# A change to a kernel

A Trainium2 kernel in Tile. Each change is traced through the code before it is run; then its result is given, and at the end why.

## The inputs

From the reference program:

~~~python
D_MODEL = 1024
BATCH = 1
SEQ = 1024
DEPTH = 1
N_META = 16
HEAD_DIM = 64
ATTN_HEADS = (D_MODEL // 2) // HEAD_DIM
KV_HEADS = 2
GQA_GROUP = ATTN_HEADS // KV_HEADS
ATTN_WIDTH = ATTN_HEADS * HEAD_DIM
KV_WIDTH = KV_HEADS * HEAD_DIM
LRU_WIDTH = D_MODEL // 2
LRU_BLOCKS = 8
LRU_BLOCK = LRU_WIDTH // LRU_BLOCKS
LRU_C = 8.0
CONV_WIDTH = 4
WINDOW = 128
BLOCK = 128
PAD = BLOCK - N_META
MIX_WIDTH = ATTN_WIDTH + LRU_WIDTH
IN_WIDTH = ATTN_WIDTH + 2 * KV_WIDTH + 2 * LRU_WIDTH
D_FF = 4 * D_MODEL
EPS = 1e-6
NEG = -1e30
kernel_name = "hymba_griffin_swa_sink_hybrid"
_drawn_inputs = setup_inputs
def setup_inputs(seed: int = 0) -> dict:
    key = jax.random.key(seed)
    ks = jax.random.split(key, 20)
    f32 = jnp.float32
    def nrm(k, shape, scale):
        return jax.random.normal(k, shape, f32) * scale
    u = jax.random.uniform(ks[10], (DEPTH, LRU_WIDTH), f32, 0.9, 0.999)
    a0 = u ** (1.0 / LRU_C)
    lru_lambda = jnp.log(a0) - jnp.log1p(-a0)
    return {
        "x": nrm(ks[0], (BATCH, SEQ, D_MODEL), 1.0),
        "meta_tokens": nrm(ks[1], (N_META, D_MODEL), 1.0),
        "g_pre_mix": 1.0 + nrm(ks[2], (DEPTH, D_MODEL), 0.05),
        "w_in": nrm(ks[3], (DEPTH, D_MODEL, IN_WIDTH), D_MODEL ** -0.5),
        "conv_w": nrm(ks[4], (DEPTH, CONV_WIDTH, LRU_WIDTH), CONV_WIDTH ** -0.5),
        "conv_b": nrm(ks[5], (DEPTH, LRU_WIDTH), 0.01),
        "w_a": nrm(ks[6], (DEPTH, LRU_BLOCKS, LRU_BLOCK, LRU_BLOCK), LRU_BLOCK ** -0.5),
        "b_a": nrm(ks[7], (DEPTH, LRU_WIDTH), 0.01),
        "w_x": nrm(ks[8], (DEPTH, LRU_BLOCKS, LRU_BLOCK, LRU_BLOCK), LRU_BLOCK ** -0.5),
        "b_x": nrm(ks[9], (DEPTH, LRU_WIDTH), 0.01),
        "lru_lambda": lru_lambda,
        "attn_sinks": nrm(ks[11], (DEPTH, ATTN_HEADS), 0.5),
        "w_out": nrm(ks[12], (DEPTH, MIX_WIDTH, D_MODEL), MIX_WIDTH ** -0.5),
        "g_post_mix": 1.0 + nrm(ks[13], (DEPTH, D_MODEL), 0.05),
        "g_pre_ffn": 1.0 + nrm(ks[14], (DEPTH, D_MODEL), 0.05),
        "w_ff1": nrm(ks[15], (DEPTH, D_MODEL, D_FF), D_MODEL ** -0.5),
        "w_ff2": nrm(ks[16], (DEPTH, D_FF, D_MODEL), D_FF ** -0.5),
        "g_post_ffn": 1.0 + nrm(ks[17], (DEPTH, D_MODEL), 0.05),
    }
def setup_inputs(seed=0):
    import zlib
    import numpy as np
    out = dict(_drawn_inputs(seed))
    spreads = {}
    factors = {'b_a': 33.567, 'b_x': 25.66, 'attn_sinks': 8.0}
    for name, (base, spread) in spreads.items():
        noise = np.random.default_rng([zlib.crc32(name.encode()), seed]).standard_normal(out[name].shape)
        drawn = base * np.exp(spread * noise) if base else spread * noise
        out[name] = __import__('jax').numpy.asarray(drawn.astype(out[name].dtype))
    for name, factor in factors.items():
        out[name] = (out[name] * factor).astype(out[name].dtype)
    return out
~~~

## The kernel

This version passes the check below. Parts that the changes do not touch are left out, as marked.

~~~python
import math
from contextlib import ExitStack, contextmanager
import concourse.bass as bass
import concourse.tile as tile
from concourse import mybir
from concourse.masks import make_identity
from concourse._compat import with_exitstack
F32 = mybir.dt.float32
F32R = mybir.dt.float32r
AF = mybir.ActivationFunctionType
ALU = mybir.AluOpType
PSUM = bass.MemoryType.PSUM
DRAM = bass.MemoryType.DRAM
P = 128
D = 1024
KC = D // P
T = 1024
NMETA = 16
TT = T + NMETA
HD = 64
NPAIR = 4
NLRU = 4
DFF = 4096
NFF = DFF // P
EPS = 1e-6
NEG = -1e30
FILL_LAG = 1000
Q_COL, K_COL, V_COL, X_COL, Y_COL = 0, 512, 640, 768, 1280
# ... lines 29 to 35 left out
):
# ... lines 37 to 39 left out
    const = ctx.enter_context(tc.tile_pool(name="const", bufs=1))
    small = ctx.enter_context(tc.tile_pool(name="small", bufs=4))
    slab = ctx.enter_context(tc.tile_pool(name="slab", bufs=1))
    ps = ctx.enter_context(tc.tile_pool(name="ps", bufs=2, space=PSUM))
    dpool = ctx.enter_context(tc.tile_pool(name="dpool", bufs=1, space=DRAM))
    bufs = {"raw": 2, "ws": 4, "a": 16, "b": 17, "c": 8, "d": 4, "e": 2}
    uid = [0]
    def slot(tag, shape, dt=F32):
        uid[0] += 1
        return slab.tile(shape, dt, tag=tag, name=f"{tag}{uid[0]}", bufs=bufs[tag])
    def pair(tag, shape):
        return slot(tag, shape, F32R), slot(tag, shape, F32R)
    def bank(tag, shape=(P, 512)):
        uid[0] += 1
        return ps.tile(list(shape), F32, tag=tag, name=f"ps_{tag}{uid[0]}")
    def f32(ap):
        return ap.bitcast(F32)
    @contextmanager
    def deferred(n):
        tc.cur_priority += n
        yield
        tc.cur_priority -= n
    last_lut = [None]
    def lut(*args, **kwargs):
        ins = nc.scalar.activation(*args, **kwargs).ins
        if last_lut[0] is not None:
            tc.add_manual_dep(
                ins, last_lut[0],
                mybir.DependencyInfo(
                    mybir.DependencyClass.NoSync, mybir.DependencyReason.DATA
                ),
                reason="lut",
            )
        last_lut[0] = ins.name
        return ins
    def split(hi, lo, src, eng=None):
        if eng is None:
            nc.scalar.copy(hi, src)
        else:
            eng.tensor_copy(hi, src)
        low = nc.vector.tensor_tensor(lo, src, f32(hi), op=ALU.subtract).ins
        mark[0] = low.name
        return low
    mark = [None]
    def behind(name, *inss):
        for ins in inss:
            tc.add_manual_dep(
                ins, name,
                mybir.DependencyInfo(
                    mybir.DependencyClass.NoSync, mybir.DependencyReason.DATA
                ),
                reason="order",
            )
    def split_scaled(hi, lo, src, scale):
        high = nc.scalar.activation(hi, src, AF.Copy, scale=scale).ins
        low = nc.vector.scalar_tensor_tensor(
            lo, src, scale, f32(hi), op0=ALU.mult, op1=ALU.subtract
        ).ins
        return high, low
    def mm3(dst, lhs, rhs, start, stop):
        (lh, ll), (rh, rl) = lhs, rhs
        nc.tensor.matmul(dst, lh, rh, start=start, stop=False, skip_group_check=True)
        nc.tensor.matmul(dst, lh, rl, start=False, stop=False, skip_group_check=True)
        last_mm[0] = nc.tensor.matmul(
            dst, ll, rh, start=False, stop=stop, skip_group_check=True
        ).ins.name
    last_mm = [None]
    ident = const.tile([P, P], F32, name="ident")
    make_identity(nc, ident)
    meta_t = slot("d", [NMETA, D])
    nc.sync.dma_start(meta_t, meta_tokens)
    xt = []
    def load_x(i):
        t_ = slot("c", [P, D])
        nc.sync.dma_start(t_, x[i * P : (i + 1) * P, :])
        xt.append(t_)
# ... lines 116 to 120 left out
    gcol = const.tile([P, 16], F32, name="gcol")
# ... lines 122 to 125 left out
    half_pow = const.tile([P, 1], F32, name="half_pow")
    nc.gpsimd.memset(half_pow, -0.5)
    def rstd_of(ssq_parts, n=P):
        ms = small.tile([P, 1], F32, name="ms", tag="ms")
        if len(ssq_parts) == 1:
            nc.gpsimd.tensor_scalar(ms[:n], ssq_parts[0], EPS, None, op0=ALU.add)
        else:
            nc.vector.scalar_tensor_tensor(
                ms[:n], ssq_parts[0], EPS, ssq_parts[1], op0=ALU.add, op1=ALU.add
            )
        rs = small.tile([P, 1], F32, name="rs", tag="rs")
# ... lines 137 to 141 left out
    eps_col = const.tile([P, 1], F32, name="eps_col")
    def load_root(ins):
        nc.gpsimd.memset(eps_col, EPS)
        root = small.tile([P, 1], F32, name="root", tag="root")
        behind(ins.name, lut(root, eps_col, AF.Sqrt))
    def root_rstd(ssq, bias, n=P):
        sd = small.tile([P, 1], F32, name="sd", tag="sd")
        lut(sd[:n], ssq, AF.Sqrt, bias=bias)
        rs = small.tile([P, 1], F32, name="rs", tag="rs")
        nc.vector.reciprocal(rs[:n], sd[:n])
        return rs[:n]
    def load_cols(cols, tag="ws"):
        raw = slot("raw", [P, KC, P])
# ... lines 155 to 165 left out
    def w_q(j):
        return load_cols(
            [((w_in, Q_COL + HD * j), HD), ((w_in, Q_COL + HD * (j + 4)), HD)]
        )
    def w_x_chunk(c):
        return load_cols([((w_in, X_COL + P * c), P)])
    def w_y_chunk(c):
        return load_cols([((w_in, Y_COL + P * c), P)])
    u = [pair("a", [P, TT]) for _ in range(KC)]
    RMS_SC = 1.0 / math.sqrt(D)
    def norm_rows(src, n, link=False):
        xn = slot("d", [P, D])
        ssq = small.tile([P, 1], F32, name="ssq", tag="ssq")
        ins = nc.scalar.activation(
            xn[:n], src, AF.Square, scale=RMS_SC, accum_out=ssq[:n]
        ).ins
# ... lines 182 to 184 left out
        ins = nc.vector.tensor_scalar(xn[:n], src, rs, None, op0=ALU.mult).ins
# ... lines 186 to 188 left out
    def project(w, pieces, sink):
        wh, wl = w
        for t0, n in pieces:
            acc = bank("acc")
            for kc in range(KC):
                uh, ul = u[kc]
                mm3(
                    acc[:, :n], (wh[:, kc, :], wl[:, kc, :]),
                    (uh[:, t0 : t0 + n], ul[:, t0 : t0 + n]),
                    kc == 0, kc == KC - 1,
                )
            sink(acc[:, :n], t0, n)
    def part(acc, w, piece, k, last=2):
        t0, n = piece
        for kc in range(KC):
            last_mm[0] = nc.tensor.matmul(
                acc[:, :n], w[k // 2][:, kc, :], u[kc][k % 2][:, t0 : t0 + n],
                start=k == 0 and kc == 0, stop=k == last and kc == KC - 1,
                skip_group_check=True,
            ).ins.name
    ALL = [(0, 272), (272, 256), (528, 256), (784, 256)]
# ... lines 210 to 212 left out
    HALF = (slice(0, HD), slice(HD, P))
# ... lines 214 to 217 left out
    km = const.tile([P, 4, P], F32R, name="km")
    vm = const.tile([P, 2, P], F32R, name="vm")
    nc.vector.tensor_copy(km.rearrange("p a b -> p (a b)"), zero)
    flip = [0]
    def normed(b):
        rows = [(meta_t, NMETA)] if b == 0 else []
        rows += [(xt[2 * b], P), (xt[2 * b + 1], P)]
        return [(norm_rows(s[:m], m), m) for s, m in rows]
    last = [None, None]
    def chained(e, ins):
        if last[e] is not None:
            behind(last[e], ins)
        last[e] = ins.name
    def high_w(raw, tag="ws"):
        hi, lo = pair(tag, [P, KC, P])
        chained(0, nc.scalar.copy(hi, raw).ins)
        return hi, lo
    def low_w(w, raw):
        chained(1, nc.vector.tensor_tensor(w[1], raw, f32(w[0]), op=ALU.subtract).ins)
    def transposed(b, xn, after=None):
        t0, n = ALL[b]
        for kc in range(KC):
            flip[0] += 1
            pt = bank(("pt", "o", "s")[flip[0] % 3])
            o = 0
            for s, m in xn:
# ... lines 244 to 246 left out
                if after:
                    behind(after, ins.ins)
                o += m
            uh, ul = u[kc]
            high = split_scaled(
                uh[:, t0 : t0 + n], ul[:, t0 : t0 + n], pt[:, :n],
                g_mix_col[:, kc : kc + 1],
            )
# ... lines 255 to 257 left out
    def fetch(cols, tag="raw"):
        raw = slot(tag, [P, KC, P])
        o = 0
        for lo, n in cols:
            nc.sync.dma_start(
                raw[:, :, o : o + n],
                w_in[:, lo : lo + n].rearrange("(k p) c -> p k c", p=P),
            )
            o += n
        return raw
    def split_w(raw, tag="ws"):
        hi, lo_ = pair(tag, [P, KC, P])
        split(hi, lo_, raw)
        return hi, lo_
# ... lines 272 to 287 left out
    nsink = const.tile([P, 8], F32, name="nsink")
# ... lines 289 to 301 left out
    def high_k(hh, src):
        return [nc.scalar.copy(hh[h][HALF[h]], src[HALF[h]]).ins for h in range(2)]
    def low_k(hh, lo, src):
        return [
            nc.vector.tensor_tensor(
                lo[h][HALF[h]], src[HALF[h]], f32(hh[h][HALF[h]]), op=ALU.subtract
            ).ins
            for h in range(2)
        ]
    def sink_k(acc, t0, n):
        o = NMETA if t0 == 0 else 0
        c = slice(t0 + o - NMETA, t0 - NMETA + n)
        parts = [([khh[0][:, c], khh[1][:, c]], [kl[0][:, c], kl[1][:, c]], acc[:, o:])]
        if o:
            m, mk = slice(0, NMETA), slice(P - NMETA, P)
            parts.append(
                ([km[:, 0, mk], km[:, 1, mk]], [km[:, 2, mk], km[:, 3, mk]], acc[:, m])
# ... lines 319 to 324 left out
        if o:
            for e in range(2):
                for ins in ops[e]:
                    chained(e, ins)
    def sink_v(acc, t0, n):
        ins = nc.scalar.copy(vt[:, t0 : t0 + n], acc).ins
        if t0 == 0:
            chained(0, ins)
    def new_q():
        q = pair("b", [P, T])
        def sink_q(acc, t0, n):
            c = slice(t0 - NMETA, t0 - NMETA + n)
            for h in range(2):
                r = HALF[h]
                nc.scalar.activation(q[h][r, c], acc[r], AF.Copy, scale=-(HD ** -0.5))
            for h in range(2):
                r, o = HALF[h], HALF[1 - h]
                nc.vector.scalar_tensor_tensor(
                    q[h][o, c], acc[r], -(HD ** -0.5), f32(q[h][r, c]),
                    op0=ALU.mult, op1=ALU.subtract,
                )
        return q, sink_q
    def new_x(tag="d"):
        xr = slot(tag, [P, TT])
        def sink_x(acc, t0, n):
            nc.scalar.copy(xr[:, t0 : t0 + n], acc)
        return xr, sink_x
    done = [None, None]
    q0, sink_q0 = new_q()
    xr0, sink_x0 = new_x("c")
    for b in range(4):
        if b:
            transposed(b, xn if b == 1 else normed(b), done[b])
        piece = ALL[b]
        if b == 0:
            acc = [bank("acc"), bank("acc")]
            for a, w in zip(acc, (wk, wv)):
                part(a, w, piece, 0)
                part(a, w, piece, 1)
            xn = [(norm_rows(xt[2], P, True), P)]
            part(acc[0], wk, piece, 2)
            sink_k(acc[0][:, : piece[1]], *piece)
            xn.append((norm_rows(xt[3], P, True), P))
            part(acc[1], wv, piece, 2)
            sink_v(acc[1][:, : piece[1]], *piece)
            wx = high_w(rx)
            low_w(wx, rx)
            for w, (t0, n), sink in ((wq, (16, 256), sink_q0), (wx, piece, sink_x0)):
                acc = bank("acc")
                for k in range(3):
                    part(acc, w, (t0, n), k)
                sink(acc[:, :n], t0, n)
            done.append(last_mm[0])
            continue
        project(wk, [piece], sink_k)
        project(wv, [piece], sink_v)
        project(wq, [piece], sink_q0)
        project(wx, [piece], sink_x0)
        done.append(last_mm[0])
    for h in range(2):
        r, o, m = HALF[h], HALF[1 - h], slice(P - NMETA, P)
        nc.gpsimd.dma_start(f32(khh[h][o]), f32(khh[h][r]))
        nc.gpsimd.dma_start(f32(km[o, h, m]), f32(km[r, h, m]))
    prm = const.tile([P, NLRU, 8], F32, name="prm")
    pp = bank("o")
    for c in range(NLRU):
        nc.tensor.transpose(
            pp[:, c * 8 : (c + 1) * 8], prm_r[:, c * P : (c + 1) * P], ident[:8, :8]
        )
    nc.vector.tensor_copy(prm.rearrange("p a b -> p (a b)"), pp[:, :32])
    nc.vector.tensor_scalar(nsink, nsink, -1.0, None, op0=ALU.mult)
    above = const.tile([P, P], F32, name="above")
    nc.gpsimd.memset(above, 1.0)
    nc.gpsimd.affine_select(
        out=above, in_=above, pattern=[[1, P]], compare_op=ALU.is_gt, fill=0.0, base=0,
        channel_multiplier=-1,
    )
    above_i = above.bitcast(mybir.dt.int32)
    far = const.tile([P, P - NMETA], F32, name="far")
    nc.gpsimd.memset(far, -NEG)
    lam = prm[:, :, 7]
    sm = [const.tile([P, NLRU], F32, name=f"sm{i}") for i in range(5)]
    base_e = const.tile([P, NLRU], F32, name="base_e")
    nc.vector.memset(base_e, math.e)
    nabs, ee, sv, s2, acc4 = sm
    nc.vector.scalar_tensor_tensor(nabs, lam, -1.0, lam, op0=ALU.mult, op1=ALU.min)
    nc.gpsimd.tensor_tensor(ee, base_e, nabs, op=ALU.pow)
    nc.vector.tensor_scalar(sv, ee, 2.0, None, op0=ALU.add)
    nc.vector.reciprocal(sv, sv)
    nc.vector.tensor_tensor(sv, sv, ee, op=ALU.mult)
    nc.vector.tensor_tensor(s2, sv, sv, op=ALU.mult)
    nc.vector.tensor_scalar(acc4, s2, 1.0 / 15, 1.0 / 13, op0=ALU.mult, op1=ALU.add)
    for k in (11, 9, 7, 5, 3, 1):
        nc.vector.tensor_tensor(acc4, acc4, s2, op=ALU.mult)
        nc.vector.tensor_scalar(acc4, acc4, 1.0 / k, None, op0=ALU.add)
    nc.vector.tensor_tensor(acc4, acc4, sv, op=ALU.mult)
    nc.vector.tensor_scalar(sv, lam, -1.0, 0.0, op0=ALU.mult, op1=ALU.max)
    nc.vector.scalar_tensor_tensor(sv, acc4, 2.0, sv, op0=ALU.mult, op1=ALU.add)
    m8sp = const.tile([P, NLRU], F32, name="m8sp")
    m4sp = const.tile([P, NLRU], F32, name="m4sp")
    nc.vector.tensor_scalar(m8sp, sv, -8.0, None, op0=ALU.mult)
    nc.vector.tensor_scalar(m4sp, sv, -4.0, None, op0=ALU.mult)
    def put_v(dst, src):
        for h in range(2):
            hi, lo = dst[h][..., HALF[h]], dst[h][..., HALF[1 - h]]
            split(hi, lo, src[..., HALF[h]])
    vmt = const.tile([P, P], F32, name="vmt")
    nc.gpsimd.memset(vmt, 0.0)
    nc.gpsimd.tensor_copy(vmt[:, P - NMETA :], vt[:, :NMETA])
    pv = bank("o")
    nc.tensor.transpose(pv[:, :P], vmt, ident)
    put_v([vm[:, 0, :], vm[:, 1, :]], pv[:, :P])
    for b in range(2):
        pv = bank("pt", (P, 4, P))
        for i in range(4):
            o = NMETA + (4 * b + i) * P
            nc.tensor.transpose(pv[:, i, :], vt[:, o : o + P], ident)
        put_v([vk[0][:, 4 * b : 4 * b + 4, :], vk[1][:, 4 * b : 4 * b + 4, :]], pv)
    at = [[None] * 4 for _ in range(2)]
    def at_pair(cp):
        for half in range(2):
            at[half][cp] = pair("b", [P, 2, 512])
    def scores(j, half, q):
        sn = slot("c", [P, 2, 4, P + 1])
        negm = small.tile([P, 2, 4], F32, name="negm", tag="negm")
        den = small.tile([P, 2, 4], F32, name="den", tag="den")
        rden = small.tile([P, 2, 4], F32, name="rden", tag="rden")
        for h in range(2):
            nc.gpsimd.tensor_copy(
                sn[:, h, :, P], nsink[:, j + 4 * h : j + 4 * h + 1].to_broadcast([P, 4])
            )
        for h in range(2):
            for bp in range(2):
                sp_ = bank("s", (P, 2, 256))
                def qk(dst, b, hi, lo):
                    c = slice(b * P, (b + 1) * P)
                    nc.tensor.matmul(
                        dst, q[h][:, c], hi, start=True, stop=False,
                        skip_group_check=True,
                    )
                    nc.tensor.matmul(
                        dst, q[h][:, c], lo, start=False, stop=True,
                        skip_group_check=True,
                    )
                for i in range(2):
                    b = 4 * half + 2 * bp + i
                    if b == 0:
                        qk(sp_[:, i, 0:P], b, km[:, h, :], km[:, 2 + h, :])
                        qk(sp_[:, i, P:256], b, khh[h][:, 0:P], kl[h][:, 0:P])
                    else:
                        c = slice((b - 1) * P, (b + 1) * P)
                        qk(sp_[:, i, :], b, khh[h][:, c], kl[h][:, c])
                s_ = sn[:, h, 2 * bp : 2 * bp + 2, 0:P]
                nc.scalar.copy(s_, sp_[:, :, P:256])
                nc.vector.copy_predicated(
                    s_, above_i.rearrange("p (a b) -> p a b", a=1).to_broadcast([P, 2, P]),
                    sp_[:, :, 0:P],
                )
                if half == 0 and bp == 0:
                    w = slice(0, P - NMETA)
                    nc.vector.copy_predicated(sn[:, h, 0, w], above_i[:, w], far)
            nc.vector.tensor_reduce(
                negm[:, h, :], sn[:, h], axis=mybir.AxisListType.X, op=ALU.min
            )
            for k in range(4):
                lut(
                    sn[:, h, k, :], sn[:, h, k, :], AF.Exp, scale=-1.0,
                    bias=negm[:, h, k : k + 1], accum_out=den[:, h, k : k + 1],
                )
            nc.vector.reciprocal(rden[:, h, :], den[:, h, :])
            nc.vector.tensor_tensor(
                sn[:, h, :, 0:P], sn[:, h, :, 0:P],
                rden[:, h, :].to_broadcast([P, 4, P]), op=ALU.mult,
            )
        return sn
    def attend(j, half, sn):
        flat = sn.rearrange("p a b c -> p (a b c)")
        pp = []
        for h in range(2):
            ph, pl = (slot("c", [P, 4, 2, P], F32R) for _ in range(2))
            pt = bank("pt")
            for i in range(4):
                nc.tensor.transpose(pt[:, i * P : (i + 1) * P], sn[:, h, i, 0:P], ident)
            pt = pt.rearrange("p (a b) -> p a b", a=4)
            split(ph[:, :, 0], pl[:, :, 0], pt)
            for p_ in (ph, pl):
                for s, g, op in ((1, 1, ALU.is_ge), (0, -1, ALU.is_gt)):
                    nc.gpsimd.affine_select(
                        out=p_[:, :, s], in_=f32(p_[:, :, 0]), pattern=[[0, 4], [g, P]],
                        compare_op=op, fill=0.0, base=0, channel_multiplier=-g,
                    )
            pp.append([t_.rearrange("p a b c -> p (a b c)") for t_ in (ph, pl)])
        for h in range(2):
            po = bank("o")
            def av(kb, oc, n, pc, first, last):
                v = vm[:, h, :] if kb == 0 else vk[h][:, kb - 1, :]
                for k, p_ in enumerate(pp[h]):
                    nc.tensor.matmul(
                        po[:, oc : oc + n], v, p_[:, pc : pc + n],
                        start=first and k == 0, stop=last and k == 1,
                        skip_group_check=True,
                    )
            kb0 = 4 * half
            av(kb0, 0, P, 0, True, False)
            for i in range(3):
                av(kb0 + 1 + i, i * P, 256, P + 256 * i, False, False)
            av(kb0 + 4, 3 * P, P, 7 * P, False, True)
            r, o = HALF[h], HALF[1 - h]
            whole = flat[r, 0:512]
            nc.scalar.copy(whole, po[o, :])
            nc.vector.tensor_tensor(whole, po[r, :], whole, op=ALU.add)
        ah, al = at[half][j // 2]
        split(ah[:, j % 2, :], al[:, j % 2, :], flat[:, 0:512])
    xc = [None] * NLRU
    def conv(c, xr, tag="d"):
        y = slot(tag, [P, TT])
        nc.vector.tensor_scalar(
            y, xr, prm[:, c, 3:4], prm[:, c, 4:5], op0=ALU.mult, op1=ALU.add
        )
        for k in (2, 1, 0):
            s = 3 - k
            nc.vector.scalar_tensor_tensor(
                y[:, s:], xr[:, : TT - s], prm[:, c, k : k + 1], y[:, s:],
                op0=ALU.mult, op1=ALU.add,
            )
        xc[c] = y
    ys = [None] * NLRU
    def fill_q(j):
        def run(w):
            q, sink = new_q()
            project(w, REAL2, sink)
            qs[j] = q
        return run
    def fill_x(c):
        def run(w):
            xr, sink = new_x()
            project(w, ALL, sink)
            conv(c, xr, "b" if c == 3 else "d")
        return run
    def fill_y(c):
        def run(w):
            y = slot("b" if c == 1 else "d", [P, T])
            def sink(acc, t0, n):
                nc.vector.tensor_copy(y[:, t0 - NMETA : t0 - NMETA + n], acc)
            project(w, REAL2, sink)
            ys[c] = y
        return run
    qs = [q0] + [None] * 3
    conv(0, xr0)
    fills = []
    for kind, j in (("q", 1), ("x", 1), ("q", 2), ("x", 2), ("q", 3), ("x", 3)):
        if kind == "q":
            fills.append((lambda j=j: w_q(j), fill_q(j)))
        else:
            fills.append((lambda j=j: w_x_chunk(j), fill_x(j)))
    for c in range(NLRU):
        fills.append((lambda c=c: w_y_chunk(c), fill_y(c)))
    loaded = [fills[0][0]()]
    def next_fill():
        i = len(loaded) - 1
        if i + 1 < len(fills):
            loaded.append(fills[i + 1][0]())
        else:
            loaded.append(None)
        fills[i][1](loaded[i])
    prev = None
    for j in range(NPAIR):
        for half in range(2):
            if j % 2 == 0 and half == 0:
                at_pair(j // 2)
            gate_after = last_lut[0]
            sn = scores(j, half, qs[j])
            if True:
                with deferred(FILL_LAG):
                    next_fill()
            if prev is not None:
                attend(*prev)
            prev = (j, half, sn)
    attend(*prev)
    graw = slot("e", [P, NLRU, P])
    for i, w in enumerate((w_a, w_x)):
        for s in range(2):
            nc.sync.dma_start(
                graw[HALF[s], :, HD * i : HD * i + HD],
                w[0, s::2].rearrange("n c d -> c n d"),
            )
    gw = slot("e", [P, 2, NLRU, P], F32R)
    behind(gate_after, nc.scalar.copy(gw[:, 0], graw).ins)
    nc.vector.tensor_tensor(gw[:, 1], graw, f32(gw[:, 0]), op=ALU.subtract)
    rg = [None] * NLRU
    def gates(c):
        ch, cl = pair("b", [P, TT])
        split(ch, cl, xc[c])
        z = [slot("c", [P, TT]) for _ in range(2)]
        for t0, n in ((0, 348), (348, 348), (696, 344)):
            acc = []
            for s in range(2):
                flip[0] += 1
                acc.append(bank(("s", "pt", "o")[flip[0] % 3]))
            for k, (a, b) in enumerate(((0, ch), (0, cl), (1, ch))):
                for s in range(2):
                    nc.tensor.matmul(
                        acc[s][:, :n], gw[HALF[s], a, c, :], b[HALF[s], t0 : t0 + n],
                        start=k == 0, stop=k == 2, skip_group_check=True,
                    )
            for s in range(2):
                lut(
                    z[s][:, t0 : t0 + n], acc[s][:, :n], AF.Sigmoid,
                    bias=prm[:, c, 5 + s : 6 + s],
                )
        gi = f32(ch)
        for s in range(2):
            nc.gpsimd.dma_start(gi[HALF[s]], z[s][HALF[1]])
        nc.gpsimd.dma_start(z[0][HALF[1]], z[1][HALF[0]])
        rg[c] = *z, gi
    def scaled_x(c):
        nc.vector.tensor_tensor(rg[c][1], rg[c][2], xc[c], op=ALU.mult)
    av = [None] * NLRU
    def decay(c):
        r = rg[c][0]
        av[c] = slot("b", [P, TT])
        lut(av[c], r, AF.Exp, scale=m8sp[:, c : c + 1])
        lut(r, r, AF.Tanh, scale=m4sp[:, c : c + 1])
    def recur(c):
        r, gi, _ = rg[c]
        lut(r, r, AF.Sqrt, scale=-1.0)
        nc.vector.scalar_tensor_tensor(r, av[c], 1.0, r, op0=ALU.add, op1=ALU.mult)
        nc.vector.tensor_tensor(gi, gi, r, op=ALU.mult)
        nc.vector.tensor_tensor_scan(r, av[c], gi, 0.0, op0=ALU.mult, op1=ALU.add)
    def rec_out(c, half, eng=None):
        o = 512 * half
        y, h = ys[c][:, o : o + 512], rg[c][0]
        nc.vector.tensor_tensor(y, y, h[:, NMETA + o : NMETA + o + 512], op=ALU.mult)
        ah, al = at[half][2 + c // 2]
        split(ah[:, c % 2, :], al[:, c % 2, :], y, eng)
    wo_raw = [None] * KC
    def load_wo(kc, tag):
        raw = slot(tag, [P, D])
        if kc < 4:
            nc.sync.dma_start(raw[0:HD, :], w_out[HD * kc : HD * kc + HD, :])
            o = HD * (kc + 4)
            nc.sync.dma_start(raw[HD:P, :], w_out[o : o + HD, :])
        else:
            nc.sync.dma_start(raw, w_out[P * kc : P * kc + P, :])
        wo_raw[kc] = raw
    wo = [None] * KC
    def split_wo(kc, tag, eng=None):
        wo[kc] = pair(tag, [P, D])
        split(wo[kc][0], wo[kc][1], wo_raw[kc], eng)
    for c in range(NLRU):
        gates(c)
    with deferred(2 * FILL_LAG):
        for c in range(NLRU):
            scaled_x(c)
    for _ in range(2):
        next_fill()
    for cs in ((0, 1), (2, 3)):
        for c in cs:
            decay(c)
        for c in cs:
            recur(c)
        if cs[0] == 0:
            load_wo(0, "raw")
            load_wo(1, "raw")
            load_wo(2, "d")
            load_wo(3, "raw")
            split_wo(0, "ws", nc.vector)
            for kc in range(1, 4):
                split_wo(kc, "a")
        at[0][2 + cs[0] // 2] = pair("b", [P, 2, 512])
        for c in cs:
            for half in range(2):
                y = ys[c][:, 512 * half : 512 * half + 512]
                lut(y, y, AF.Gelu_apprx_tanh)
        for c in cs:
            rec_out(c, 0, nc.vector if c == 1 else None)
        for kc in range(4 + cs[0], 6 + cs[0]):
            load_wo(kc, ("d", "raw")[kc % 2])
            split_wo(kc, "a")
    for cp in (2, 3):
        at[1][cp] = pair("b", [P, 2, 512])
    for c in range(NLRU):
        rec_out(c, 1)
    gmix_b = slot("e", [P, D])
    nc.scalar.dma_start(gmix_b, g_post_mix[0].partition_broadcast(P))
    t4_dram = dpool.tile([P, 2, 4, 512], F32, name="t4_dram")
    u2f = [[None] * 4 for _ in range(2)]
    def out_mm(t, po, kcs):
        half, o = t // 4, (t % 4) * P
        s = slice(o, o + P)
        for n in range(2):
            c = slice(512 * n, 512 * n + 512)
            for kc in kcs:
                ah, al = at[half][kc // 2]
                mm3(
                    po[n], (ah[:, kc % 2, s], al[:, kc % 2, s]),
                    (wo[kc][0][:, c], wo[kc][1][:, c]), kc == 0, kc == KC - 1,
                )
    def out_banks(t):
        tag = ("pt", "o", "acc", "s", "pt", "acc", "s", "pt")[t]
        return [bank(tag), bank(tag)]
    def out_norm(t, po):
        xr = slot("d", [P, D])
        nc.sync.dma_start(xr, x[t * P : (t + 1) * P, :])
        h = slot("raw", [P, D])
        ssq = [small.tile([P, 1], F32, name=f"sq{n}", tag=f"sq{n}") for n in range(2)]
        for n in range(2):
            c = slice(512 * n, 512 * n + 512)
            nc.scalar.activation(
                h[:, c], po[n], AF.Square, scale=RMS_SC, accum_out=ssq[n]
            )
        rs = rstd_of(ssq)
        for n in range(2):
            c = slice(512 * n, 512 * n + 512)
            nc.vector.scalar_tensor_tensor(
                h[:, c], po[n], rs, gmix_b[:, c], op0=ALU.mult, op1=ALU.mult
            )
        nc.vector.tensor_tensor(h, h, xr, op=ALU.add)
        nc.sync.dma_start(out[t * P : (t + 1) * P, :], h)
        ssq2 = small.tile([P, 1], F32, name="ssq", tag="ssq")
        nc.scalar.activation(xr, h, AF.Square, scale=RMS_SC, accum_out=ssq2)
        rs2 = rstd_of([ssq2])
        nc.vector.tensor_scalar(xr, h, rs2, None, op0=ALU.mult)
        return xr
    def u2_tiles(t, xn):
        half = t // 4
        if u2f[half][0] is None:
            u2f[half] = [slot("c", [P, 2, 512]) for _ in range(4)]
        o = (t % 4) * P
        for k4 in range(0, KC, 4):
            pt = bank("o", (P, 4, P))
            for i in range(4):
                kc = k4 + i
                nc.tensor.transpose(pt[:, i, :], xn[:, kc * P : (kc + 1) * P], ident)
            for i in range(0, 4, 2):
                kc = k4 + i
                dst = u2f[half][kc // 2]
                if k4:
                    nc.vector.tensor_tensor(
                        dst[:, :, o : o + P], pt[:, i : i + 2, :],
                        g_ffn_col[:, kc : kc + 2].to_broadcast([P, 2, P]), op=ALU.mult,
                    )
                    continue
                for n in range(2):
                    nc.scalar.activation(
                        dst[:, n, o : o + P], pt[:, i + n, :], AF.Copy,
                        scale=g_ffn_col[:, kc + n : kc + n + 1],
                    )
    w1v = w_ff1.rearrange("(b k p) c -> b p k c", b=2, p=P)
    def w1_load(dst, b, p, a0, a1):
        c0 = 256 * p
        nc.sync.dma_start(dst, w1v[b][:, :, c0 + P * a0 : c0 + P * a1])
    def combine(dst, x0, x1, op):
        return nc.vector.tensor_tensor(dst, x0, x1, op=op).ins
    def operand(tiles):
        pairs = []
        for t_ in tiles:
            hi, lo = pair("b", [P, 2, 512])
            split(hi, lo, t_)
            pairs.append((hi, lo))
        return pairs
    def product(acc, w, op, first):
        wh, wl = w
        for kc in range(4):
            hh, ll = op[kc // 2]
            mm3(
                acc, (wh[:, kc, :], wl[:, kc, :]), (hh[:, kc % 2, :], ll[:, kc % 2, :]),
                first and kc == 0, kc == 3,
            )
    LO, HI = slice(0, P), slice(P, 2 * P)
    s_dram = dpool.tile([16, P, 4, 256], F32, name="s_dram")
    def prep_a(p, late=None):
        r0 = slot("raw", [P, 4, 256])
        w1_load(r0, 0, p, 0, 2)
        r1 = slot("a" if 2 <= p < 6 else "d", [P, 4, 256])
        w1_load(r1, 1, p, 0, 2)
        a11, a21, a12, a22 = r0[:, :, LO], r0[:, :, HI], r1[:, :, LO], r1[:, :, HI]
        sums = [
            combine(a22, a21, a22, ALU.add), combine(a21, a11, a21, ALU.subtract)
        ]
        if late:
            behind(late, *sums)
        hi, lo = pair("ws", [P, 4, 256])
        if p in a11_early:
            split(hi[:, :, HI], lo[:, :, HI], a21)
            first = a11_early[p]
        else:
            split(hi, lo, r0)
            first = hi[:, :, LO], lo[:, :, LO]
        combine(a11, a22, a11, ALU.subtract)
        hl = slot("e", [P, 2, 4, P], F32R)
        split(hl[:, 0], hl[:, 1], a11)
        combine(a12, a12, a11, ALU.subtract)
        nc.gpsimd.dma_start(s_dram[p], r1)
        return first, (hl[:, 0], hl[:, 1]), (hi[:, :, HI], lo[:, :, HI])
    def early(b, p0, hl):
        raw = slot("raw", [P, 2, 4, P])
        for k in range(2):
            w1_load(raw[:, k], b, p0 + k, 0, 1)
        split(*hl, raw)
        return {p0 + k: (hl[0][:, k], hl[1][:, k]) for k in range(2)}
    a11_early, a12_early = {}, {}
    def fetch_b(p):
        r1 = slot(("e", "raw")[p % 2], [P, 4, 256])
        nc.sync.dma_start(r1, s_dram[p])
        return r1
    def prep_b(p):
        hi, lo = pair("ws", [P, 4, 256])
        split(hi, lo, raw_b.pop(p))
        return (hi[:, :, HI], lo[:, :, HI]), (hi[:, :, LO], lo[:, :, LO])
    def fetch_c(p):
        r1 = slot(("e", "raw")[third.index(p) % 2], [P, 4, 256])
        w1_load(r1, 1, p, 0, 2)
        return r1
    def prep_c(p):
        r1 = raw_c.pop(p)
        hi, lo = pair("ws", [P, 4, 256])
        split(hi, lo, r1)
        return (hi[:, :, LO], lo[:, :, LO]), (hi[:, :, HI], lo[:, :, HI])
    fb = {k: [None] * 8 for k in ("11", "12", "21", "22")}
    FTAG = {
        "11": ["d", "b", "d", "b", "c", "b", "b", "b"],
        "12": ["a"] * 8, "21": ["a"] * 8, "22": ["c"] * 7 + ["d"],
    }
    def block(k, p):
        q = p // 2
        if fb[k][q] is None:
            fb[k][q] = slot(FTAG[k][q], [P, 2, 512])
        return fb[k][q][:, p % 2, :]
    def activate(k, q):
        t_ = fb[k][q]
        nc.scalar.activation(t_, t_, AF.Relu)
        return nc.scalar.activation(t_, t_, AF.Square).ins
    pos = [out_banks(t) for t in range(4)]
    for t in range(4):
        out_mm(t, pos[t], range(4))
    for t in range(4):
        out_mm(t, pos[t], range(4, 6))
    xns = {}
    wa, ya = {}, {}
    ESH = [P, 2, 4, P]
    def p1(p, w):
        ya[p] = bank(("acc", "s")[p // 2 % 2])
        product(ya[p], w, b11, True)
        nc.scalar.copy(block("11", p), ya[p])
    def p2(p, w):
        y2 = bank("pt")
        product(y2, w, b21, True)
        nc.vector.tensor_tensor(block("11", p), y2, block("11", p), op=ALU.add)
    for t in range(8):
        po = pos[t] if t < 4 else out_banks(t)
        out_mm(t, po, range(6 if t < 4 else 0, KC))
        for t_ in {4: (0,), 5: (2,), 6: (4,), 7: (5,)}.get(t, ()):
            u2_tiles(t_, xns[t_])
        xns[t] = out_norm(t, po)
        for t_ in {4: (1,), 5: (3,), 7: (6,)}.get(t, ()):
            u2_tiles(t_, xns[t_])
# ... lines 882 to 897 left out
    def t_sums(c):
        for i in range(2):
            combine(t3[i][:, :, c], u2f[1][2 + i][:, :, c], u2f[1][i][:, :, c], ALU.subtract)
            combine(t2[i][:, :, c], t3[i][:, :, c], u2f[0][i][:, :, c], ALU.add)
            hi, lo = ot2[i]
            split(hi[:, :, c], lo[:, :, c], t2[i][:, :, c])
# ... lines 904 to 914 left out
    for i in range(2):
        behind(urgent, split(*ot3[i], t3[i]))
    wa[1] = prep_a(1, urgent)
    def t_rest(k):
        i = k % 2
        if k < 2:
            behind(mark[0], combine(u2f[1][i], u2f[1][i], u2f[0][i], ALU.subtract))
        elif k < 4:
            behind(mark[0], combine(t2[i], u2f[0][2 + i], t2[i], ALU.subtract))
        else:
            hl = pair("a", [P, 2, 512])
            late = mark[0]
            behind(late, split(*hl, t2[i]))
            for n in range(2):
                nc.sync.dma_start(t4_dram[:, n, 2 * i : 2 * i + 2, :], f32(hl[n]))
    raw_b, raw_c = {}, {}
    for p in range(16):
        if p + 2 < 16:
            wa[p + 2] = prep_a(p + 2, None if p else urgent)
        if p >= 13:
            raw_b[p - 13] = fetch_b(p - 13)
# ... lines 936 to 949 left out
    def p5(p):
        yb[p] = bank(("pt", "o")[p % 2])
        product(yb[p], wb[p][0], ot1, True)
        nc.vector.tensor_tensor(block("22", p), yb[p], block("21", p), op=ALU.add)
# ... lines 954 to 975 left out
    def product_by_parts(acc, w, op):
        for k, (a, b) in enumerate(((0, 0), (1, 0), (0, 1))):
            for kc in range(4):
                nc.tensor.matmul(
                    acc, w[a][:, kc, :], op[kc // 2][b][:, kc % 2, :],
                    start=k == 0 and kc == 0, stop=k == 2 and kc == 3,
                    skip_group_check=True,
                )
    w2v = w_ff2.rearrange("(q s a p) (b c) -> q a b p s c", s=2, a=2, p=P, b=2)
    ADD, SUB = ALU.add, ALU.subtract
    PLAN = [
# ... lines 987 to 994 left out
    LASTW = [
# ... lines 996 to 998 left out
    def fetch_2(n):
        i, q = steps[n]
        wx = PLAN[i][1]
        tags = (("raw", "e"), ("e", "raw"))[n % 2] if i < 6 else LASTW[q]
        raws = []
        for (a, b), tag in zip(wx[:2], tags):
            if len(wx) == 3 and wx[2] is ADD and raws and (
                q % 3 < 2 if i < 6 else tag is None
            ):
                nc.gpsimd.dma_start(raws[0], w2v[q, a, b], accum_op=ADD)
# ... lines 1009 to 1013 left out
    def prep_2(n, tag="ws"):
        i, q = steps[n]
        fx, wx, _ = PLAN[i]
        raws = raw_2.pop(n)
        if len(raws) == 2:
            ins = combine(raws[0], raws[0], raws[1], wx[2])
            if i == 6:
                behind(w_low[0], ins)
        wh, wl = pair(tag, [P, 2, 512])
        w_low[0] = split(wh, wl, raws[0]).name
        if len(fx) == 3:
            f = slot("b", [P, 2, 512])
            combine(f, fb[fx[0]][q], fb[fx[1]][q], fx[2])
        else:
            f = fb[fx[0]][q]
        fh, fl = pair("b", [P, 2, 512])
# ... lines 1030 to 1037 left out
    for n, p in enumerate(third):
# ... lines 1039 to 1051 left out
        if n == 0:
            product_by_parts(y4, wc[p][1], ot4)
        else:
            product(y4, wc[p][1], ot4, True)
        nc.vector.tensor_tensor(block("21", p), y4, block("21", p), op=ALU.add)
# ... lines 1057 to 1060 left out
    COLS = (slice(0, 512), slice(512, 1024))
    def squares(sq, src, n):
        p_ = small.tile([P, 1], F32, name=f"sq{n}", tag=f"sq{n}")
        nc.scalar.activation(sq, src, AF.Square, scale=RMS_SC, accum_out=p_)
        return p_
    def finish_early(j):
        acc = facc["1", j]
        o = slot("a", [P, D])
        ssq = [squares(o[:, c], acc[:, c], n) for n, c in enumerate(COLS)]
        nc.scalar.activation(ssq[0], ssq[0], AF.Identity, bias=eps_col)
        rs = root_rstd(ssq[1], ssq[0])
        nc.vector.scalar_tensor_tensor(
            o, acc, rs, gffn_b, op0=ALU.mult, op1=ALU.mult
        )
        t = 4 + j
        nc.gpsimd.dma_start(out[t * P : (t + 1) * P, :], o, accum_op=ALU.add)
    halves = {}
    def finish_half(j):
        o = slot("a", [P, D])
        acc, c = facc["0", j], COLS[1]
        ssq = small.tile([P, 1], F32, name=f"late{j}", tag=f"late{j}", bufs=1)
# ... lines 1082 to 1086 left out
        if j > 2:
            h = slot("d", [P, D])
            nc.sync.dma_start(h, out[j * P : (j + 1) * P, :])
            behind(w_low[0], combine(o[:, c], acc[:, c], gffn_b[:, c], ALU.mult))
        halves[j] = h, o, ssq
    def finish_late(j, y, parts):
        h, o, ssq = halves[j]
        acc = facc["0", j]
        for k, c in enumerate(parts):
            yield k
            ins = combine(acc[:, c], y[k], acc[:, c], ALU.add)
            if k == 1:
                behind(w_low[0], ins)
            if j < 3:
                w_low[0] = nc.vector.scalar_tensor_tensor(
# ... lines 1102 to 1106 left out
            part = small.tile([P, 1], F32, name=f"part{k}", tag=f"part{k}")
# ... lines 1108 to 1123 left out
    def evict(i, j, y, late):
        for half, b, sign in PLAN[i][2]:
            if (half, j) not in facc:
                facc[half, j] = slot("b" if half == "1" else "a", [P, D])
            dst = facc[half, j][:, COLS[b]]
            if (half, j, b) not in written:
                written.add((half, j, b))
                nc.scalar.activation(dst, y, AF.Copy, scale=sign)
            elif sign > 0:
                behind(late, combine(dst, y, dst, ALU.add))
            else:
                behind(late, combine(dst, dst, y, ALU.subtract))
    def step_mm(acc, j, q, ops, cols):
        fh, fl, wh, wl = ops
        c = slice(j * P, (j + 1) * P)
        for s_ in range(2):
            mm3(
                acc, (fh[:, s_, c], fl[:, s_, c]),
                (wh[:, s_, cols], wl[:, s_, cols]),
                q == 0 and s_ == 0, q == 7 and s_ == 1,
            )
    HALVES = (slice(0, 256), slice(256, 512))
    def col_parts(i, j):
        return HALVES if i == 6 and j == 3 else COLS[:1]
    LAST = 3
    EARLY = [(5, 3), (5, 5), (5, 7), (6, 1)]
    old = None
    fetched = 3
    for n, (i, q) in enumerate(steps):
        while fetched < min(n + (4 if n < 45 else 6), len(steps)):
            raw_2[fetched] = fetch_2(fetched)
            fetched += 1
        if n + 1 < len(steps):
            late = w_low[0]
            ready[n + 1] = prep_2(n + 1, "a" if n + 1 >= len(steps) - LAST else "ws")
        if q == 0:
            old = None if i == 0 else accs
            accs = [[bank(("acc", "s", "pt", "o")[j])] for j in range(4)]
            if i == 6:
# ... lines 1163 to 1183 left out
_INS = ['x', 'meta_tokens', 'g_pre_mix', 'w_in', 'conv_w', 'conv_b', 'w_a', 'b_a', 'w_x',
        'b_x', 'lru_lambda', 'attn_sinks', 'w_out', 'g_post_mix', 'g_pre_ffn', 'w_ff1',
        'w_ff2', 'g_post_ffn']
_OUTS = [((1, 1024, 1024), 'float32')]
def kernel(**inputs):
# ... lines 1189 to 1197 left out
    for name in _INS:
        a = _np.ascontiguousarray(inputs[name])
        arrays[f"in_{name}_dram"] = a
        args.append(nc.dram_tensor(f"in_{name}_dram", a.shape, _mybir.dt.from_np(a.dtype), kind="ExternalInput").ap())
    for i, (shape, dtype) in enumerate(_OUTS):
        dt = _mybir.dt.from_np(_np.dtype(dtype))
        args.append(nc.dram_tensor(f"out_{i}_dram", shape, dt, kind="ExternalOutput").ap())
    with _tile.TileContext(nc, schedule_with_timeline_sim=True) as tc:
        hybrid_layer(tc, *args)
    r = _run(nc, [arrays], core_ids=[0])
# ... lines 1208 to 1210 left out
~~~

## The check

Each version is built for the chip and then run in the instruction-level simulator with its race detector on. The run must end, and the outputs must be finite and agree with the reference within bounds. A version can fail by a data race, a semaphore race, a deadlock, NaN or inf, wrong values, a read of memory that it has not written, or a refusal by the build. The simulator fills memory that was never written with NaN and refuses most reads of bytes that still belong to an earlier tile. Tile gives a tile its slot at its first write; tiles of one tag take their slots in the order in which the code first writes them, while other ready work may be reordered; a deadlock over slots is found when the kernel is built. The race detector takes semaphore waits and drains, with what follows from them, as order. Queue order serves between TensorE's matmuls and transposes, except in the row-tile case below; on another engine it does not order a compute instruction's write after an earlier compute instruction's read, whatever the distance. It also counts as data races, when nothing orders them, two engines on one PSUM bank and 32-partition quadrant, reads included; two matmuls from different row tiles of one tiling mode into one bank and quadrant; and two Pool instructions in which different Q7 cores both read or both write the same 16 partitions, the cores being counted from each operand's start partition. A wait on an engine's compute instruction covers its earlier compute instructions. Most reads of SBUF or PSUM bytes last written under another tensor's name are refused, padding included.

## Change 1, to the kernel above

~~~diff
--- before.py
+++ after.py
@@ -548,7 +548,7 @@
                 op0=ALU.mult, op1=ALU.add,
             )
         xc[c] = y
-    ys = [None] * NLRU
+    ys, y_copies = [None] * NLRU, {}
     def fill_q(j):
         def run(w):
             q, sink = new_q()
@@ -565,7 +565,8 @@
         def run(w):
             y = slot("b" if c == 1 else "d", [P, T])
             def sink(acc, t0, n):
-                nc.vector.tensor_copy(y[:, t0 - NMETA : t0 - NMETA + n], acc)
+                ins = nc.vector.tensor_copy(y[:, t0 - NMETA : t0 - NMETA + n], acc).ins
+                y_copies.setdefault(c, ins.name)
             project(w, REAL2, sink)
             ys[c] = y
         return run
@@ -638,7 +639,7 @@
         nc.gpsimd.dma_start(z[0][HALF[1]], z[1][HALF[0]])
         rg[c] = *z, gi
     def scaled_x(c):
-        nc.vector.tensor_tensor(rg[c][1], rg[c][2], xc[c], op=ALU.mult)
+        return nc.vector.tensor_tensor(rg[c][1], rg[c][2], xc[c], op=ALU.mult).ins
     av = [None] * NLRU
     def decay(c):
         r = rg[c][0]
@@ -673,11 +674,10 @@
         split(wo[kc][0], wo[kc][1], wo_raw[kc], eng)
     for c in range(NLRU):
         gates(c)
-    with deferred(2 * FILL_LAG):
-        for c in range(NLRU):
-            scaled_x(c)
-    for _ in range(2):
+    for c in range(2, NLRU):
         next_fill()
+        for k in (0, 1) if c == 2 else (2, 3):
+            behind(y_copies[c], scaled_x(k))
     for cs in ((0, 1), (2, 3)):
         for c in cs:
             decay(c)
~~~

### Trace

1. The hunks, in the diff's order.
- `ys, y_copies = [None] * NLRU, {}` adds a Python dict. No chip memory is touched.
- `fill_y`'s `sink` keeps the `.ins` of its `tensor_copy` and records the first name per chunk with `setdefault`. The tile is still `slot("b" if c == 1 else "d", [P, T])`, and the banks are the "acc" banks of `project`.
- `scaled_x` now returns its instruction. Its operands stay `rg[c][1]` (tag "c"), `rg[c][2]` (the bitcast of `ch`, tag "b") and `xc[c]`.
- The four `scaled_x` calls under `deferred(2 * FILL_LAG)`, followed by two `next_fill()` calls, become a loop over c = 2, 3. Each trip runs one `next_fill()`, then two `scaled_x` calls placed by `behind(y_copies[c], ...)`. No tag count, shape or semaphore line changes.

2. Does `y_copies[c]` exist when it is read? `fills` has ten entries: q1, x1, q2, x2, q3, x3, y0, y1, y2, y3. `loaded` starts with one entry. In the pair loop, `NPAIR` × 2 = 8 calls of `next_fill` are made.
- First call: i = 0, loads x1's weights and runs q1.
- Fifth call: i = 4, loads x3's weights and runs q3.
- Eighth call: i = 7, loads y2's weights and runs y1.

In the new loop, c = 2 has i = 8, so y3's weights are loaded and `fill_y(2)` runs. With c = 3, i = 9, so `None` is appended and `fill_y(3)` runs. `project(w, REAL2, sink)` calls the sink while tracing, so the key is set before the read. The definition of `REAL2` is left out, but the same sink fills all of `y` with it. No KeyError arises here.

3. Which chunks get scaled? `for k in (0, 1) if c == 2 else (2, 3)` parses as a conditional iterable. Trip c = 2 gives k = 0, 1 and trip c = 3 gives k = 2, 3. Each of the four chunks is scaled exactly once, after `gates(k)` has filled `rg[k]`. The values computed would be those of the old code.

4. What does `behind` ask for? `tc.add_manual_dep(ins, name, ...)` is used by `lut` with the new instruction first and the earlier name second, so `ins` follows `name`. Hence `scaled_x(0)` and `scaled_x(1)` follow the first copy into y2's tile, and `scaled_x(2)` and `scaled_x(3)` follow the first copy into y3's tile. All of these are Vector instructions. The named instruction is always traced earlier, so the manual edges alone point backwards. The slots have to be added before this can be called free of cycles.

5. Can y2's first copy get its slot? Its tag is "d", and `bufs` gives `"d": 4`. The holders of "d" are listed in first-write order from the convolutions on.
- `xr0` came from `new_x("c")`, so it is not in "d".
- `conv(0, xr0)` uses the default tag "d", so xc[0] holds one slot.
- x1: `new_x()` takes "d" for xr1, and `conv(1, xr, "d")` takes "d" for xc[1]. xr1 is free once that conv is done. Live: xc[0], xc[1].
- x2: xr2 and xc[2] both take "d". At the peak the four are xc[0], xc[1], xr2 and xc[2]. After the conv, xr2 is free.
- x3: xr3 takes the fourth slot, and `conv(c, xr, "b" if c == 3 else "d")` puts xc[3] in "b". After that conv, xr3 is free.
- y0: tag "d", so it takes the fourth slot. Live: xc[0], xc[1], xc[2], y0, which is four of four.
- y1: tag "b", so no change.

`scores`, `attend`, `at_pair` and `gates` take from "c", "b" and `small`, and `graw` and `gw` take from "e". None of them touches "d". At y2, all four slots of "d" are held.

6. When is each of those four released? A slot is released only after every access to its tile.
- y0 is read and written by `lut(y, y, AF.Gelu_apprx_tanh)` and `rec_out(0, half)`, including `rec_out(c, 1)` in the last loop. All of these are traced much later.
- xc[0] is read by `split(ch, cl, xc[c])` in `gates(0)` and by `scaled_x(0)`.
- xc[1] is read by the same split in `gates(1)` and by `scaled_x(1)`.
- xc[2] is read by the same split in `gates(2)` and by `scaled_x(2)`.

In the old code all four `scaled_x` were traced ahead of the two fills. They depended only on the gate products and DMAs, so xc[0] and xc[1] could be released and y2 and y3 took their slots. The `deferred` block lowered priority only and put no edge between them and the fills.

7. Does the new order close a cycle? Take y2's first `tensor_copy`, called Y2.
- Y2 needs a "d" slot, so it waits for the release of xc[0], xc[1], xc[2] or y0.
- xc[0] needs `scaled_x(0)`, which follows Y2 by `behind(y_copies[2], scaled_x(0))`.
- xc[1] needs `scaled_x(1)`, which follows Y2 by the same line.
- xc[2] needs `scaled_x(2)`, which follows Y3, the first copy into y3's tile. y3 is also "d", and tiles of one tag are first written in code order, so Y3 comes after Y2.
- y0 needs `rec_out(0, 0)`, which multiplies by `rg[0][0]` from `recur(0)`. `recur(0)` reads `gi`, meaning `rg[0][1]`, and so needs `scaled_x(0)`, hence Y2 again.

Every branch returns to Y2. Reordering of other ready work cannot help, since none of the four releases is reachable without Y2. Changing which slot is chosen does not help either.

8. Could the NoSync class of the edge loosen this? NoSync asks for no semaphore, but the edge still constrains the scheduler's ordering, and `chained`, `lut` and `behind` rely on that. The slot wait in step 7 is a scheduling condition as well, so both halves of the cycle are met in the same pass, while the kernel is built.

9. Remaining places, briefly. For "b", y1 and xc[3] sit where they sat before, and `scaled_x(3)` still precedes `decay`. The operands of `scaled_x` are all SBUF float32 tiles, legal on Vector. `rg[c][1]` is written by the Sigmoid `lut` and read by the DMAs before `scaled_x` overwrites it. That order is a tracked dependency, unchanged by the move. PSUM "acc" use by the fills is the same. No other fault appears.

10. Weighing: the cycle through the four "d" slots holds on every schedule and needs no hidden line, since `bufs`, `conv`, `fill_x`, `fill_y` and the new loop are all printed. No race or wrong value could come first, because the scheduler should run out of progress at y2's first copy. The forecast is a slot deadlock reported by the build.

Verdict before the run: it deadlocks (chance of passing: 3 in 100).

### Result

The version deadlocked.

~~~text
DeadlockException: Deadlock detected!
Tile d334_2627 (needed by I-2653, InstTensorCopy from kernel.py::568) is waiting for a slot of tag 'd' of pool 'slab' (bufs=4); all of that tag's slots are held by d113_931, d146_1227, d188_1620, d251_2135.
Tile ps_acc338_2683 (needed by I-2684, InstMatmult from kernel.py::101) is waiting for a slot of tag 'acc' of pool 'ps' (bufs=2); all of that tag's slots are held by ps_acc335_2628, ps_acc336_2654.
Tile a348_2767 (needed by I-2769, InstTensorCopy from kernel.py::77) is waiting for a slot of tag 'a' of pool 'slab' (bufs=16); all of that tag's slots are held by a10_94, a11_95, a12_96, a13_97, a14_98, a15_99, a16_100, a17_101, a18_102, a19_103, a20_104, a21_105, a6_90, a7_91, a8_92, a9_93.
Tile raw359_2797 (needed by I-2798, InstDMACopy from kernel.py::669) is waiting for a slot of tag 'raw' of pool 'slab' (bufs=2); all of that tag's slots are held by raw343_2754, raw345_2760.
Tile ps_pt393_3149 (needed by I-3151, InstMatmult from kernel.py::101) is waiting for a slot of tag 'pt' of pool 'ps' (bufs=2); all of that tag's slots are held by ps_pt377_2861, ps_pt378_2862.
Tile ps_s423_3383 (needed by I-3385, InstMatmult from kernel.py::101) is waiting for a slot of tag 's' of pool 'ps' (bufs=2); all of that tag's slots are held by ps_s383_2867, ps_s384_2868.
If the tiles on a line above must be live at the same time, raise bufs= for their tag or give some of them another tag.
  line 1205, in kernel: with _tile.TileContext(nc, schedule_with_timeline_sim=True) as tc:
~~~

## Trying a fix

Step 7 found this fault: d334_2627, needed by I-2653, the tensor_copy at 568, is y2; the four "d" holders match xc[0], xc[1], xc[2] and y0. A repair must let scaled_x(0) and scaled_x(1) precede y2's first copy, so each pair needs the preceding chunk's copy as its anchor.

~~~diff
--- before.py
+++ after.py
@@ -676,7 +676,7 @@
         gates(c)
     for c in range(2, NLRU):
+        for k in (0, 1) if c == 2 else (2, 3):
+            behind(y_copies[c - 1], scaled_x(k))
         next_fill()
-        for k in (0, 1) if c == 2 else (2, 3):
-            behind(y_copies[c], scaled_x(k))
     for cs in ((0, 1), (2, 3)):
         for c in cs:
~~~

The first pair follows y1's copy, and y1 is in "b", written before any gates pair. That pair then frees xc[0] and xc[1], enough for y2 and y3; the second pair follows y2's copy. y_copies[1] is set by the eighth fill. No tile is added. The remaining risk is a shortage in "b" or "ws" that the first deadlock hid, through left-out lines; the tile order in those tags is unchanged, so it weighs little. Chance of passing: 88 in 100.

The patched version passed the check.

The pass confirms that the cycle is gone; the patched version was not run on a chip. The patch cures the fault. "Must" and "each pair needs" overstate it: one early release serves y2, a second y3, and `scaled_x(2)` and `scaled_x(3)` could have stayed behind y3's copy. The first pair's hold is given up: y1 already precedes the gates' "b" tiles. Neither the new anchors nor the move of the `scaled_x` loop ahead of `next_fill()` was tested alone.

## Why change 1 failed

The deciding rule comes from the check's description: a tile takes its slot at its first write, and tiles of one tag are first written in the order of the code. A manual edge that puts the release of a slot behind such a write can therefore close a cycle.

Before the change, the `scaled_x` calls came ahead of the two fills and no edge tied them to the copies, since `deferred` only shifts priority.

On a chip. The build stops while the instructions are being ordered, so no program exists and nothing reaches a chip.

The trace in hindsight. The forecast was right. Step 7 decided it, by following all four "d" holders found in step 5 back to y2's first copy. The counts hold on recounting: ten fills, eight calls in the pair loop, i = 8 and 9 in the new loop, and four live tiles against four slots. Step 8 partly inferred that a NoSync edge binds the ordering pass; the deadlock bears that out. Step 2 rested on the left-out `REAL2` only for the pieces, and the cycle does not need their number. Step 9 named no second fault, and the patched version's pass showed none.

To carry over. When a manual order edge puts any use of a live tile behind the first write of a new tile, list the live holders of the new tile's tag and, where they fill its slots, check that at least one can be released without that write.
